# A change to a kernel

A Trainium2 kernel in raw Bass. Each change is traced through the code before it is run; then its result is given, and at the end why.

## The inputs

From the reference program:

~~~python
D_MODEL = 1024
BATCH = 1
SEQ = 512
DEPTH = 1
CHUNK = 64
Q_BLOCK = 128
NORM_EPS = 1e-6
MASK_VALUE = -1e30
TINY = 1e-30
MIX_WIDTH = D_MODEL
HGRN_HEADS = 4
HGRN_WIDTH = MIX_WIDTH // 4
HGRN_KEY_DIM = HGRN_WIDTH // HGRN_HEADS
HGRN_VAL_DIM = HGRN_WIDTH // HGRN_HEADS
POOL_WINDOWS = (2, 4, 8, 16)
POOL_GROUPS = len(POOL_WINDOWS)
POOL_WIDTH = MIX_WIDTH // 4
POOL_GROUP_DIM = POOL_WIDTH // POOL_GROUPS
FOX_HEADS = 8
FOX_WIDTH = MIX_WIDTH // 2
FOX_HEAD_DIM = FOX_WIDTH // FOX_HEADS
IN_WIDTHS = (HGRN_WIDTH, HGRN_WIDTH, HGRN_WIDTH, HGRN_WIDTH,
             POOL_WIDTH, POOL_WIDTH,
             FOX_WIDTH, FOX_WIDTH, FOX_WIDTH, FOX_WIDTH, FOX_HEADS)
IN_WIDTH = int(sum(IN_WIDTHS))
IN_SPLIT_POINTS = tuple(int(v) for v in np.cumsum(IN_WIDTHS)[:-1])
RWKV_HEAD = 64
RWKV_HEADS = D_MODEL // RWKV_HEAD
RWKV_DIM = RWKV_HEADS * RWKV_HEAD
DECAY_LORA = 64
ICLR_LORA = 64
GATE_LORA = 160
GN_EPS = 64e-5
RWKV_COLS = sum(RWKV_SPLIT)
NSA_HEAD = 64
CONV_W = 3
def setup_inputs(seed=0):
    out = dict(first_inputs(seed))
    for name, value in second_inputs(seed + 1).items():
        if name != "x":
            out[name + "_2"] = value
    return out
def setup_inputs(seed=0):
    import zlib
    import numpy as np
    out = dict(_drawn_inputs(seed))
    spreads = {}
    factors = {'rwkv_a0_2': 2.791, 'rwkv_ln_b_2': 4.801, 'cmp_pos_k_2': 8.0, 'ffn_conv_b_2': 4.124}
    for name, (base, spread) in spreads.items():
        noise = np.random.default_rng([zlib.crc32(name.encode()), seed]).standard_normal(out[name].shape)
        drawn = base * np.exp(spread * noise) if base else spread * noise
        out[name] = __import__('jax').numpy.asarray(drawn.astype(out[name].dtype))
    for name, factor in factors.items():
        out[name] = (out[name] * factor).astype(out[name].dtype)
    return out
~~~

## The kernel

This version passes the check below. Parts that the changes do not touch are left out, as marked.

~~~python
import concourse.bass as bass
from concourse import mybir
from contextlib import ExitStack
FP32 = mybir.dt.float32
FP32R = mybir.dt.float32r
ALU = mybir.AluOpType
ACT = mybir.ActivationFunctionType
AX = mybir.AxisListType
P = 128
T = 512
TT = T // P
D = 1024
KT = D // P
DH = 64
# ... lines 15 to 45 left out
N_PCOLS = _pack([("pre_norm", KT), ("mix_pre", KT), ("ffn_pre", KT), ("hgrn_norm", 2), ("pool_scale", 2),
# ... lines 47 to 56 left out
def build_program(nc, d, x_saved, fc_saved, out):
    with ExitStack() as ctx:
        sems = {}
        def sem(name):
            if name not in sems:
                sems[name] = ctx.enter_context(nc.semaphore(name))
            return sems[name]
# ... lines 64 to 66 left out
        par = tensor("par", N_PCOLS)
        stat = tensor("stat", 256)
        start = (nc.sbuf_base + 31) // 32 * 32
        tensor("memory", MEMORY)
# ... lines 71 to 99 left out
        def over(ap, n):
            return ap.unsqueeze(1).broadcast_to([P, n, ap.shape[1]])
        def along(ap, n):
            return ap.unsqueeze(2).broadcast_to([P, ap.shape[1], n])
        def across(col):
            return col.broadcast_to([P, DH])
        ident, head_ones = cst("ident"), cst("head_ones")
# ... lines 107 to 159 left out
        m_gram, m_low, m_blk = view(at, 256), view(at + 256, DH), view(at + 320, DH)
        m_e, m_one = view(at + 384, 2, DH), view(at + 512, DH)
        m_reset = view(at + 576, T)
        at += 1088
        a_r = view(at, 2, TT, 2, P)
        b_h, k_h = view(at + 2048, 2, T), view(at + 3072, 2, T)
        at += 4096
        v_tok, b_tok, k_tok = (view(at + 1024 * n, TT, 256) for n in range(3))
# ... lines 168 to 170 left out
        gram = view(at, TT, 4, 256)
        pw_even, invt, inv, mid = (view(at + 4096 + 1024 * n, TT, 4, DH) for n in range(4))
        pw_odd, pwt = inv, mid
        m_all, s_all, s_part = (view(at + 4096 + 1024 * n, 2, 2, TT, DH) for n in (0, 2, 3))
        s_all = s_all.rearrange("p a b c v -> p (a b c v)").rearrange("p (m n v) -> p m n v", n=2, v=DH)
        ba, br, ka, kr = (gram[:, :, :, n * DH:(n + 1) * DH] for n in range(4))
        r_q, k_q, v_q, lw_q, b_q, pm_q, pi_q, pp_q, av_q, kk_q, t1_q, t2_q = (
            view(1024 * n if n < 4 else at + 1024 * (n - 4), 2, T) for n in range(12))
        x_a, w_a = view(0, TT, 4, P), view(2048, TT, 4, P)
        e_m = [view(2048 + 1024 * m, TT, 4, DH) for m in range(2)]
# ... lines 181 to 184 left out
        v_mid, y_q = (view(1024 * n, TT, 256, of=extra) for n in range(2))
        low = view(2048, TT, 4, DH, of=extra)
        v_by_head = v_mid.rearrange("p c (h v) -> p c h v", v=DH)
        g_q, t3_q = (b_h.rearrange("p n t -> p (n t)"), k_h.rearrange("p n t -> p (n t)"))
        g_q, t3_q = (x.rearrange("p (c x) -> p c x", c=TT) for x in (g_q, t3_q))
# ... lines 190 to 242 left out
        base = {}
# ... lines 244 to 298 left out
        J = {}
        def job(*key):
            J[key] = total[0]
            total[0] += 1
        def twice(q, *kinds):
            for kind in kinds:
                for n in range(2):
                    job(q, kind, n)
        for q in range(4):
# ... lines 308 to 310 left out
            job(q, "k", 1)
            job(q, "r", 0)
            job(q, "ss")
            job(q, "r", 1)
            twice(q, "kk")
            job(q, "v", 0)
            if q:
                twice(q - 1, "out")
            job(q, "v", 1)
            twice(q, "tb", "tk", "low")
            for c in range(TT):
                for x in range(2):
# ... lines 323 to 349 stand in the diff
            twice(q, "s")
            if q < 3:
                job(q + 1, "k", 0)
            twice(q, "y")
            job(q, "st")
        jobs("kcvc", 4)
        twice(3, "out")
        for n in range(8):
            job("q", n)
            for key in ((), ("hidden", 0), ("hidden", 1), ("blocks", 0), ("blocks", 1), ("gates", 0), ("gates", 1), ())[n:n + 1]:
                if key:
                    job(*key)
# ... lines 362 to 381 left out
        def ra(q, kind, n=0):
            return J[q, kind, n]
# ... lines 384 to 390 left out
        def ps(j):
            return bank[bank_use(j)[0]][:, :]
        def wait_full(eng, j):
            b, n = bank_use(j)
            eng.wait_ge(full[b], n + 1)
        def wait_read(eng, j):
            b, n = bank_use(j)
            eng.wait_ge(free[b], n + 1)
        def claim(pe, j):
            b, n = bank_use(j)
            if n:
                pe.wait_ge(free[b], n)
            elif b >= FEW_BANKS:
                pe.wait_ge(sem("hg_taken"), b - FEW_BANKS + 1)
# ... lines 405 to 430 left out
        def tokens(job, w, a, width, rows=D, by_tile=False):
# ... lines 432 to 434 left out
            while k < rows // P:
                nk = min(2 * per_piece, rows // P - k)
                src = w[k * P:(k + nk) * P, a:a + width].rearrange("(k p) c -> p k c", p=P)
# ... lines 438 to 454 left out
        for name, at_ in (("f", 256), ("q", 0), ("ga", 768), ("gb", 1280)):
            first_pair(name, 0, at_)
        tokens(base["p1", "i"], w1, 512, 256)
        for name, at_, pairs in (("gc", 3072, 2), ("u", 1024, 1), ("qc", 1536, 2), ("kc", 2048, 2)):
# ... lines 459 to 510 left out
        def phase_loads(act, name, pairs):
            for dst, src in pairs:
                act.dma_start(dst, src).then_inc(sem("loaded_" + name), 16)
# ... lines 514 to 530 left out
        L_LN = [plan_loads("ln", [(ln_q[:, 0, :], d["g_ln_w"][:, 256 * q:256 * q + 256]),
# ... lines 532 to 586 left out
        def _(sp):
            for i in range(TT):
                sp.dma_start(x_tok[:, i, :], d["x"][i * P:(i + 1) * P, :]).then_inc(x_in[i], 16)
            def load(name, pairs):
                for dst, src in pairs:
                    sp.dma_start(dst, src).then_inc(sem("loaded_" + name), 16)
            for n, loads in enumerate(uses):
# ... lines 594 to 618 left out
                for dst, src in loads:
                    sp.dma_start(dst, src).then_inc(w_loaded[n % RAW_SLOTS], 16)
            for i in range(TT):
                for hf in range(2) if i == TT - 1 else (None,):
                    part = slice(0, D) if hf is None else slice(512 * hf, 512 * hf + 512)
                    sp.wait_ge(sem("result_ready"), i + 1 + (hf or 0))
                    sp.dma_start(out[i * P:(i + 1) * P, part], x_tok[:, i, part]).then_inc(sem("result_out"), 16)
            sp.wait_ge(sem("result_out"), 16 * (TT + 1))
        @block.tensor
        def _(pe):
            def mm(o, w, x, first=True, last=True):
                return pe.matmul(o, w, x, start=first, stop=last)
            def fill(j, ins):
                ins.then_inc(full[bank_use(j)[0]], 1)
            def transposes(j, tiles, width=P):
                claim(pe, j)
                for i, t in enumerate(tiles):
                    ins = pe.transpose(ps(j)[:, i * P:(i + 1) * P], t, ident)
                fill(j, ins)
# ... lines 638 to 647 left out
            def to_channels(j, x, turned=None):
                w = take_piece()
                claim(pe, j)
                for k in range(KT):
                    if turned:
                        wait_read(pe, base[turned] + k)
# ... lines 654 to 656 left out
            def to_tokens(j0, x, width, ready=None, by_tile=False):
                k0, kt = 0, x[0].shape[1]
                while k0 < kt:
                    w = [take_piece()]
                    nk = w[0][0].shape[1]
                    two = by_tile and k0 + 2 * nk == kt
# ... lines 663 to 692 left out
            def attend(name, between=()):
                order = base[name]
                done, quads, quad, probs, pt = ATT[name]
                def scores(s, b):
                    w = (tile_of(s) + 1) * P
                    at_ = b * w if shared(s) else 0
# ... lines 699 to 753 left out
            def level_products(i):
# ... lines 755 to 760 left out
                if LEVELS[i] != 64:
# ... lines 762 to 764 left out
                    for c in range(TT):
                        for n in range(2):
                            at_ = (2 * c + n) * DH
                            for x in range(2):
                                half = slice(x * DH, x * DH + DH)
                                for z in range(2):
                                    tok = slice(c * P + z * DH, c * P + z * DH + DH)
# ... lines 772 to 775 left out
                for pair in range(2):
# ... lines 777 to 779 left out
                    for m in range(4):
                        c, n = 2 * pair + m // 2, m % 2
                        for x in range(2):
                            half = slice(x * DH, x * DH + DH)
                            tok = slice(c * P, (c + 1) * P)
# ... lines 785 to 815 left out
            for n in range(2):
                for c in range(TT):
                    tok = slice(c * P, (c + 1) * P)
# ... lines 819 to 831 left out
            def spread(j, scale, n):
                claim(pe, j)
                for c in range(TT):
                    for x in range(2):
                        at_ = 4 * c + 2 * n + x
# ... lines 837 to 859 left out
            for n in range(3):
                to_channels(base["lora"] + n, h_both, None if n else "n2")
            to_channels(J[0, "k", 0], h_both)
            have(pe, "rwkv")
# ... lines 864 to 885 stand in the diff
                    transposes(J[q, "out", n], [y_q[:, c, n * P:(n + 1) * P] for c in range(TT)])
            def some_channels(j, w, ks):
                for k in ks:
                    ins = mm3(ps(j), [v[:, k, :] for v in w], [v[:, k, :] for v in h_both], k == 0, k == KT - 1)
                return ins
            for q in range(4):
                for kind, half in (("decay", slice(0, 64)), ("a", slice(64, 128))):
                    for n in range(2):
                        j = J[q, kind, n]
                        c0 = (2 * q + n) * P
                        claim(pe, j)
                        fill(j, mm(ps(j), lora_w[half, c0:c0 + P], lo_wa[half, :]))
# ... lines 898 to 908 left out
                fill(J[q, "v", 0], some_channels(J[q, "v", 0], w_v, range(3, KT)))
# ... lines 910 to 913 left out
                for kind, src in (("tb", b_h), ("tk", k_h)):
                    for n in range(2):
                        transposes(J[q, kind, n], [src[:, n, i * P:(i + 1) * P] for i in range(TT)])
                pe.wait_ge(sem("operands_ready"), 2 * (q + 1))
                for x in range(2):
                    claim(pe, J[q, "low", x])
                for c in range(TT):
# ... lines 921 to 929 stand in the diff
                    for x in range(2):
                        claim(pe, J[q, "gram", c, x])
                    for n in range(2):
                        for m, src in enumerate((b_h, k_h)):
# ... lines 934 to 990 stand in the diff
                        tok = slice((2 * g + c) * P, (2 * g + c + 1) * P)
# ... lines 992 to 1021 stand in the diff
                                for z in range(2):
                                    j = J[q, "e", g, z]
                                    for x in range(2):
                                        h = 2 * n + x
                                        ins = mm(ps(j)[both[x], at_:at_ + DH], w_a[both[z], c, h, DH:P],
                                                 b_tok[both[z], c, h * DH:(h + 1) * DH] if m else br[both[z], c, h, :])
                                    if c == 2 * g + 1 and m == 1 and n == 1:
                                        fill(j, ins)
                for z in range(2):
                    claim(pe, J[q, "s", z])
                for c in range(TT):
                    for n in range(2):
                        at_ = P * 2 * n + DH * c
# ... lines 1035 to 1106 left out
            def hidden(m):
# ... lines 1108 to 1110 left out
                for n in range(2):
                    wait_read(pe, base["kcvc"] + 2 * m + n)
# ... lines 1113 to 1205 left out
        def _(act):
# ... lines 1207 to 1212 left out
            def run(o, i, f, **kw):
                return act.activation(o, i, f, **kw)
            def read(j, ins):
                ins.then_inc(free[bank_use(j)[0]], 1)
            def copy_out(j, o, scale=1.0, width=512, parts=slice(0, P)):
                wait_full(act, j)
                read(j, run(o, ps(j)[parts, 0:width], ACT.Copy, scale=scale))
            next_piece = [0]
            def stream_more():
# ... lines 1222 to 1227 left out
                run(hi, raw, ACT.Copy).then_inc(w_hi, 1)
            def stream_to(j, ahead=1):
                while next_piece[0] < min(piece_of[j] + 1 + ahead, len(pieces)):
                    stream_more()
            def hi_of(name, o, i):
                run(o, i, ACT.Copy).then_inc(sem(name + "_hi"), 1)
            def norm_hi(n, gain):
                for k in range(KT):
                    j = base["n%d" % (n + 1)] + k
                    wait_full(act, j)
                    run(h_hi[:, k, :], ps(j), ACT.Copy, scale=params(gain, k)).then_inc(sem("h_hi"), 1)
# ... lines 1239 to 1285 left out
            run(ident_r, ident, ACT.Copy).then_inc(sem("mask_ready"), 1)
# ... lines 1287 to 1293 left out
            for name in P1:
                j = base["p1", name]
                stream_to(j)
                kind, n = name.rstrip("0123456789"), int(name[-1]) if name[-1].isdigit() else 0
# ... lines 1298 to 1346 left out
            for c in range(2):
                act.wait_ge(sem("hg_summed"), c + 1)
                run(hg_o[:, c, :], bank[6 + c][:, :], ACT.Copy).then_inc(sem("hg_taken"), 1)
# ... lines 1350 to 1396 left out
            def to_mix(j, rest):
# ... lines 1398 to 1403 left out
                run(z_pad[:, m % 2, 1:513], ps(j), ACT.Copy)
                read(j, run(z_c[:, m % 2, :], ps(j), ACT.Copy, scale=rest))
            act.wait_ge(sem("rest_ready"), 1)
            for n in range(3):
                to_mix(base["lora"] + n, mu_rest[:, 24 + n:25 + n])
            act.wait_ge(sem("mixed"), 3)
# ... lines 1410 to 1420 stand in the diff
            def y_out(q):
                o = y_q.rearrange("p c (n x v) -> p c n x v", n=2, x=2)
                halves_ = (slice(0, DH), slice(DH, P))
                for x in range(2):
                    j = J[q, "y", x]
                    wait_full(act, j)
                    src = ps(j).rearrange("p (c n v) -> p c n v", c=TT, n=2)
                    if x == 0:
                        ins = run(o[:, :, :, x, :], src, ACT.Copy)
                    else:
                        for z in range(2):
                            ins = run(o[halves_[z], :, :, x, :], src[halves_[1 - z]], ACT.Copy)
# ... lines 1433 to 1439 left out
            for q in range(4):
# ... lines 1441 to 1455 left out
                run(pm_q, b_q, ACT.Exp, bias=stat[:, 32:33], scale=LOG_DECAY).then_inc(sem("decays_ready"), 1)
# ... lines 1457 to 1469 left out
                    act.wait_ge(sem("gates_ready"), q)
                for kind, dst in (("tb", b_tok), ("tk", k_tok), ("tv", v_tok)):
                    for n in range(2):
                        j = J[q, kind, n]
# ... lines 1474 to 1500 stand in the diff
                    stream_to(J[q + 1, "k", 1])
                for x in range(2):
                    wait_read(act, J[q, "y", x])
                run(sq_q, y_q, ACT.Square).then_inc(sem("gn_squared"), 1)
            act.wait_ge(sem("gates_ready"), 4)
            root("gn", 3, stat[:, 56:72], stat[:, 56:72])
            for m, dst in enumerate((xk, xv)):
                for n in range(2):
                    j = base["kcvc"] + 2 * m + n
# ... lines 1510 to 1638 left out
        def _(pool):
            pool_step = sem("pool_step")
            steps = [0]
            def after(ins):
                ins.then_inc(pool_step, 1)
                steps[0] += 1
                pool.wait_ge(pool_step, steps[0])
# ... lines 1646 to 1653 left out
            for c in range(2):
# ... lines 1655 to 1660 left out
                else:
# ... lines 1662 to 1664 left out
                    after(pool.tensor_copy(b[up, 16:528], a[up, 16:528]))
                after(pool.tensor_tensor(b[:, 16:528], b[:, 16:528], inv_count[:, c, :], ALU.mult))
# ... lines 1667 to 1670 left out
            def scale_output(q):
                pool.wait_ge(sem("gates_ready"), q + 1)
                pool.wait_ge(sem("y_scaled"), q + 1)
                after(pool.tensor_tensor(y_q, y_q, g_q, ALU.mult))
                pool.tensor_tensor(y_q, y_q, t3_q, ALU.add).then_inc(sem("rwkv_o_ready"), 1)
# ... lines 1676 to 1699 stand in the diff
                    wait_read(pool, J[q, "tv", n])
                wait_read(pool, J[q, "bonus"])
                v16, t16 = (x.rearrange("p c (h v) -> p (c h) v", v=DH) for x in (v_tok, t3_q))
                after(pool.tensor_tensor(t16, v16, along(bonus, DH), ALU.mult))
                after(pool.tensor_tensor(t3_q, t3_q, over(ln_q[:, 1, :], TT), ALU.add))
                after(pool.tensor_tensor(t3_q, t3_q, g_q, ALU.mult))
                pool.tensor_tensor(g_q, g_q, over(ln_q[:, 0, :], TT), ALU.mult).then_inc(sem("gates_ready"), 1)
            scale_output(3)
        @block.vector
        def _(dve):
# ... lines 1710 to 1715 left out
            def after(step):
                dve.wait_ge(dve_step, step)
            def then(ins):
                after(mark(ins))
            def read(j, ins):
                ins.then_inc(free[bank_use(j)[0]], 1)
            def tt(o, a, b, op):
                return dve.tensor_tensor(o, a, b, op)
# ... lines 1724 to 1735 left out
            def stream_to(j, ahead=1):
                while next_piece[0] < min(piece_of[j] + 1 + ahead, len(pieces)):
                    stream_more()
# ... lines 1739 to 1780 left out
            def attend(name, bias, factor, finish, between=()):
                order = base[name]
                done, quads, _, probs, _ = ATT[name]
                def minimum(s, n):
                    w, j = (tile_of(s) + 1) * P, order["S", s, n]
                    at_ = n // 2 * w if shared(s) else 0
# ... lines 1787 to 1836 left out
            def level_take(i):
# ... lines 1838 to 1850 left out
                for x in range(2):
# ... lines 1852 to 1856 left out
                    for z in range(2):
                        part = slice(z * DH, z * DH + DH)
# ... lines 1859 to 1862 left out
            def state_take(c):
                j = base["hs", c]
                wait_full(dve, j)
                both = over(head_ones, 2)
                p2 = ps(j)[:, 0:256].rearrange("p (n v) -> p n v", n=2)
                if c == 0:
                    read(j, tt(hg_state[:, 0], p2, both, ALU.mult))
                    wait_read(dve, j)
                    ts(stat[:, 34:35], stat[:, 24:25], 1.0).then_inc(sem("hg_states"), 1)
# ... lines 1872 to 1879 left out
            for name in P1:
# ... lines 1881 to 1895 left out
                elif name == "q1":
                    for n in range(2):
                        wait_read(dve, base["p1", f"q{n}"])
                    ts(stat[:, 22:23], q_a[:, 1, 0:1], 1.0).then_inc(sem("silu_done"), 2)
# ... lines 1900 to 1941 left out
            def fox_finish(k, j):
                tiles, tok = slice(2 * (k // TT), 2 * (k // TT) + 2), slice(tile_of(k) * P, (tile_of(k) + 1) * P)
                o = mix_t[:, 4 + 2 * (k // TT):6 + 2 * (k // TT), tok]
                two = ps(j).rearrange("p (m b t) -> p m b t", m=2, b=2)
# ... lines 1946 to 1948 left out
                if k % TT == TT - 1:
                    wait_read(dve, j)
                    ts(stat[:, 161:162], stat[:, 16:17], 1.0).then_inc(sem("mix_ready"), 1)
# ... lines 1952 to 1989 left out
            ts(mu_rest, par[:, at_mu:at_mu + 27], -1.0, 1.0, ALU.mult, ALU.add).then_inc(sem("rest_ready"), 1)
            mixes = [0]
            def mix(j, o, mu):
# ... lines 1993 to 1996 left out
                stt(o, z_pad[:, m % 2, 0:512], mu, z_c[:, m % 2, :], ALU.mult, ALU.add).then_inc(sem("mixed"), 1)
            for n, o in enumerate((lo_wa, lo_g1, lo_g2)):
                mix(base["lora"] + n, o, params("mu_lora", n))
            by_16 = lambda t: t.rearrange("p c (h v) -> p (c h) v", v=DH)
            ms, scale = stat[:, 56:72], stat[:, 72:88]
            def norm_sums(q):
                dve.wait_ge(sem("gn_squared"), q + 1)
                then(dve.reduce_sum(ms, by_16(sq_q), axis=AX.X))
                ts(ms, ms, 1.0 / DH, 64e-5, ALU.mult, ALU.add).then_inc(sem("gn_ms"), 1)
            def norm_scale(q):
                dve.wait_ge(sem("gn_root"), q + 1)
                then(dve.reciprocal(scale, ms))
                tt(by_16(y_q), by_16(y_q), along(scale, DH), ALU.mult).then_inc(sem("y_scaled"), 1)
            def mix_of(q, kind, n):
                o, k = {"r": (r_q, 0), "k": (k_q, 8), "v": (v_q, 16)}[kind]
# ... lines 2012 to 2021 stand in the diff
                mix_of(q, "k", 0)
                stream_to(J[q, "k", 1])
                for n in range(2):
# ... lines 2025 to 2029 left out
                after(m)
# ... lines 2031 to 2074 left out
                for x in range(2):
                    j = J[q, "low", x]
                    wait_full(dve, j)
                    read(j, tt(low[:, :, x:4:2, :], ps(j).rearrange("p (c n s) -> p c n s", c=TT, n=2),
                               m_low.unsqueeze(1).unsqueeze(1).broadcast_to([P, TT, 2, DH]), ALU.mult))
                for c in range(TT):
                    for x in range(2):
                        j = J[q, "gram", c, x]
# ... lines 2083 to 2124 stand in the diff
                    for z in range(2):
                        j = J[q, "e", g, z]
                        wait_full(dve, j)
                        o, e2 = a_r[:, :, two, 1, z * DH:(z + 1) * DH], ps(j).rearrange("p (m n c t) -> p m n c t", m=2, n=2, c=2)
                        tt(o, e2[:, 0], o, ALU.add)
                        read(j, tt(m_all[:, z, :, two, :], e2[:, 1], one, ALU.add))
                for z in range(2):
                    j = J[q, "s", z]
                    wait_full(dve, j)
                    read(j, tt(s_part[:, z].rearrange("p n c v -> p (n c) v"), ps(j).rearrange("p (m v) -> p m v", v=DH),
                               along(last_p[:, z:16:2], DH), ALU.mult))
# ... lines 2136 to 2198 left out
            def block_softmax(i):
# ... lines 2200 to 2208 left out
                tt(s3, s3, along(stat[:, 104:120], 32), ALU.subtract).then_inc(sem("cmp_shifted"), 1)
# ... lines 2210 to 2216 left out
                tt(s3, s3, along(stat[:, 136:152], 32), ALU.mult).then_inc(sem("cmp_probs"), 1)
# ... lines 2218 to 2245 left out
            def nsa_finish(k, j):
                o = nsa_o[:, k // TT, tile_of(k) * P:(tile_of(k) + 1) * P]
                two = ps(j).rearrange("p (m b t) -> p m b t", m=2, b=2)
# ... lines 2249 to 2254 left out
            ts(stat[:, 161:162], stat[:, 16:17], 1.0).then_inc(sem("nsa_o_ready"), 1)
# ... lines 2256 to 2351 left out
    tok = (np.arange(TT)[None, :, None] * P + np.arange(P)[:, None, None]).astype(f)
# ... lines 2353 to 2363 left out
    par = np.zeros((P, N_PCOLS), np.float32)
# ... lines 2365 to 2369 left out
    mu = a["rwkv_mu_2"][0]
# ... lines 2371 to 2419 left out
~~~

## The check

Each version is built for the chip and then run in the instruction-level simulator with its race detector on. The run must end, and the outputs must be finite and agree with the reference within bounds. A version can fail by a data race, a semaphore race, a deadlock, NaN or inf, wrong values, a read of memory that it has not written, or a refusal by the build. The simulator fills memory that was never written with NaN and refuses most reads of bytes that still belong to an earlier tile.

## Change 1, to the kernel above

~~~diff
--- before.py
+++ after.py
@@ -323,27 +323,17 @@
                     job(q, "gram", c, x)
             twice(q, "tv")
             job(q, "bonus")
-            for lev, kinds in enumerate((("pa", "pb"), ("pa", "pb", "pd"), ("pa", "pd"))):
-                for g in range(2):
-                    for kind in kinds:
-                        job(q, kind, g, lev)
+            for kind, lev in (("pa", 0), ("pb", 0), ("g", 0), ("pa", 1), ("pb", 1), ("pd", 1), ("ta", None), ("pa", 2), ("pd", 2),
+                              ("g", 1), ("pd", 3), ("x0", None), ("mu", 0), ("mx", None), ("my", 0), ("mz", None), ("mu", 1),
+                              ("my", 1)):
+                if kind == "g":
+                    job(q, kind, lev)
+                else:
+                    for x in range(2):
+                        job(q, kind, x, *(() if lev is None else (lev,)))
             for g in range(2):
-                job(q, "pd", g, 3)
-                job(q, "x0", g)
-            for g in range(2):
-                job(q, "mx", g)
-                job(q, "mu", g, 0)
-            twice(q, "ta")
-            for g in range(2):
-                job(q, "my", g, 0)
-                job(q, "mz", g)
-            for g in range(2):
-                job(q, "mu", g, 1)
-                job(q, "g", g)
-            for g in range(2):
-                job(q, "my", g, 1)
-            for c in range(TT):
-                job(q, "w", c)
+                for x in range(2):
+                    job(q, "w", g, x)
             for g in range(2):
                 for z in range(2):
                     job(q, "e", g, z)
@@ -864,22 +854,23 @@
             pe.wait_ge(sem("lora_ready"), 1)
             both = (slice(0, DH), slice(DH, P))
             heads = [(n, x, 2 * n + x, both[x]) for n in range(2) for x in range(2)]
-            def pair_of_tiles(j, g, w, x):
-                claim(pe, j)
-                for c in (2 * g, 2 * g + 1):
-                    for h in range(4):
-                        at_ = (4 * (c % 2) + h) * DH
-                        for z in both:
-                            ins = mm(ps(j)[z, at_:at_ + DH], w[z, c, h, :], x[z, c, h, :])
-                fill(j, ins)
-            def turned(j, g, w):
-                claim(pe, j)
-                for c in (2 * g, 2 * g + 1):
-                    for h in range(4):
-                        at_ = (4 * (c % 2) + h) * DH
-                        for z in both:
-                            ins = mm(ps(j)[z, at_:at_ + DH], w[z, c, h, :], ident[z, z])
-                fill(j, ins)
+            def product(kind, w, x, *lev, cross=True, plus=None, plus_for=()):
+                js = [J[(q, kind, n, *lev)] for n in range(2)]
+                for j in js:
+                    claim(pe, j)
+                for c in range(TT):
+                    for n in range(2):
+                        at_ = (2 * c + n) * DH
+                        for par in range(2):
+                            for z in range(2):
+                                rows, o = both[z], ps(js[par])[both[z ^ (par if cross else 0)], at_:at_ + DH]
+                                more = par in plus_for
+                                right = x if x is None else x[rows, c, 2 * n + par, :]
+                                ins = mm(o, w[rows, c, 2 * n + par, :], ident[rows, rows] if x is None else right, True, not more)
+                                if more:
+                                    ins = mm(o, ident[rows, rows], plus[rows, c, 2 * n + par, :], False, True)
+                            if c == TT - 1 and n == 1:
+                                fill(js[par], ins)
             def rwkv_out(q):
                 pe.wait_ge(sem("rwkv_o_ready"), q + 1)
                 for n in range(2):
@@ -921,9 +912,10 @@
                     for n in range(2):
                         at_ = (2 * c + n) * DH
                         for x in range(2):
-                            for z in both:
-                                tok = slice(c * P + z.start, c * P + z.stop)
-                                ins = mm(ps(J[q, "low", x])[z, at_:at_ + DH], a_r[both[x], n, c, 0, z], b_h[both[x], n, tok])
+                            for z in range(2):
+                                tok = slice(c * P + z * DH, c * P + z * DH + DH)
+                                ins = mm(ps(J[q, "low", x])[both[z ^ x], at_:at_ + DH], a_r[both[x], n, c, 0, both[z]],
+                                         b_h[both[x], n, tok])
                             if c == TT - 1 and n == 1:
                                 fill(J[q, "low", x], ins)
                 for c in range(TT):
@@ -934,57 +926,21 @@
                             at_ = 256 * n + P * m
                             for x in range(2):
                                 j = J[q, "gram", c, x]
-                                for z in both:
-                                    tok = slice(c * P + z.start, c * P + z.stop)
-                                    ins = mm(ps(j)[z, at_:at_ + P], src[both[x], n, tok], a_r[both[x], n, c, :, z])
+                                for z in range(2):
+                                    tok = slice(c * P + z * DH, c * P + z * DH + DH)
+                                    w, right = src[both[x], n, tok], a_r[both[x], n, c, :, both[z]]
+                                    if m or x == 0:
+                                        ins = mm(ps(j)[both[z], at_:at_ + P], w, right)
+                                    else:
+                                        for y in range(2):
+                                            ins = mm(ps(j)[both[1 - z ^ y], at_ + DH * y:at_ + DH * y + DH], w, right[:, y, :])
                                 if n == 1 and m == 1:
                                     fill(j, ins)
                 pe.wait_ge(sem("mixed"), 3 + 6 * (q + 1))
                 for n in range(2):
                     transposes(J[q, "tv", n], [v_q[:, n, c * P:(c + 1) * P] for c in range(TT)])
                 by_head(J[q, "bonus"], t1_q)
-                for g in range(2):
-                    pe.wait_ge(sem("powers_started"), 2 * q + g + 1)
-                    for c in (2 * g, 2 * g + 1):
-                        for x in range(2):
-                            wait_read(pe, J[q, "gram", c, x])
-                    pair_of_tiles(J[q, "pa", g, 0], g, ba, pw_even)
-                    pair_of_tiles(J[q, "pb", g, 0], g, pw_even, ba)
-                for g in range(2):
-                    wait_read(pe, J[q, "pa", g, 0])
-                    wait_read(pe, J[q, "pb", g, 0])
-                    pair_of_tiles(J[q, "pa", g, 1], g, pwt, pw_odd)
-                    pair_of_tiles(J[q, "pb", g, 1], g, pw_odd, pwt)
-                    pe.wait_ge(sem("inv_started"), 2 * q + g + 1)
-                    pair_of_tiles(J[q, "pd", g, 1], g, pw_odd, invt)
-                for g in range(2):
-                    wait_read(pe, J[q, "pa", g, 1])
-                    wait_read(pe, J[q, "pb", g, 1])
-                    pair_of_tiles(J[q, "pa", g, 2], g, pwt, pw_even)
-                    wait_read(pe, J[q, "pd", g, 1])
-                    pair_of_tiles(J[q, "pd", g, 2], g, pw_even, invt)
-                pe.wait_ge(sem("v_centred"), q + 1)
-                for g in range(2):
-                    wait_read(pe, J[q, "pa", g, 2])
-                    wait_read(pe, J[q, "pd", g, 2])
-                    pair_of_tiles(J[q, "pd", g, 3], g, pw_odd, invt)
-                    pair_of_tiles(J[q, "x0", g], g, ka, v_by_head)
-                for g in range(2):
-                    wait_read(pe, J[q, "pd", g, 3])
-                    turned(J[q, "mx", g], g, invt)
-                    pe.wait_ge(sem("between_ready"), 4 * q + g + 1)
-                    pair_of_tiles(J[q, "mu", g, 0], g, e_m[0], invt)
-                for n in range(2):
-                    transposes(J[q, "ta", n], [a_r[:, n, c, 0, :] for c in range(TT)])
-                for g in range(2):
-                    wait_read(pe, J[q, "mx", g])
-                    wait_read(pe, J[q, "mu", g, 0])
-                    pair_of_tiles(J[q, "my", g, 0], g, inv, mid)
-                    pair_of_tiles(J[q, "mz", g], g, mid, inv)
-                for g in range(2):
-                    wait_read(pe, J[q, "my", g, 0])
-                    pe.wait_ge(sem("between_ready"), 4 * q + g + 3)
-                    pair_of_tiles(J[q, "mu", g, 1], g, e_m[1], invt)
+                def gates_part(g):
                     j = J[q, "g", g]
                     claim(pe, j)
                     for c in range(2):
@@ -992,30 +948,83 @@
                         mm(ps(j)[:, c * 256:(c + 1) * 256], lo_g1[:, tok], g2_a[:, 256 * q:256 * q + 256], True, False)
                         ins = mm(ps(j)[:, c * 256:(c + 1) * 256], lo_g2[:, tok], g2_b[:, 256 * q:256 * q + 256], False, True)
                     fill(j, ins)
+                def settled(kind, *lev):
+                    for x in range(2):
+                        wait_read(pe, J[(q, kind, x, *lev)])
+                pe.wait_ge(sem("powers_started"), q + 1)
+                for c in range(TT):
+                    for x in range(2):
+                        wait_read(pe, J[q, "gram", c, x])
+                product("pa", ba, pw_even, 0)
+                product("pb", pw_even, ba, 0)
+                gates_part(0)
+                settled("pa", 0)
+                settled("pb", 0)
+                product("pa", pwt, pw_odd, 1)
+                product("pb", pw_odd, pwt, 1)
+                pe.wait_ge(sem("inv_started"), q + 1)
+                product("pd", pw_odd, invt, 1, plus=invt, plus_for=(1,))
+                for x in range(2):
+                    claim(pe, J[q, "ta", x])
+                for c in range(TT):
+                    for n in range(2):
+                        at_ = (2 * c + n) * DH
+                        for x in range(2):
+                            for z in range(2):
+                                ins = mm(ps(J[q, "ta", x])[both[z ^ x], at_:at_ + DH], a_r[both[x], n, c, 0, both[z]],
+                                         ident[both[x], both[x]])
+                            if c == TT - 1 and n == 1:
+                                fill(J[q, "ta", x], ins)
+                settled("pa", 1)
+                settled("pb", 1)
+                product("pa", pwt, pw_even, 2)
+                settled("pd", 1)
+                product("pd", pw_even, invt, 2, plus=invt, plus_for=(1,))
+                gates_part(1)
+                settled("pa", 2)
+                settled("pd", 2)
+                product("pd", pw_odd, invt, 3, plus=invt, plus_for=(1,))
+                pe.wait_ge(sem("v_centred"), q + 1)
+                product("x0", ka, v_by_head)
+                settled("pd", 3)
+                pe.wait_ge(sem("between_ready"), 2 * q + 1)
+                product("mu", e_m[0], invt, 0)
+                product("mx", invt, None)
+                settled("mu", 0)
+                settled("mx")
+                product("my", inv, mid, 0, plus=invt, plus_for=())
+                product("mz", mid, inv, cross=False, plus=inv, plus_for=())
+                settled("my", 0)
+                pe.wait_ge(sem("between_ready"), 2 * q + 2)
+                product("mu", e_m[1], invt, 1)
+                settled("mu", 1)
+                settled("mz")
+                product("my", inv, mid, 1)
+                settled("my", 1)
+                settled("x0")
+                settled("ta")
                 for g in range(2):
-                    wait_read(pe, J[q, "mu", g, 1])
-                    wait_read(pe, J[q, "mz", g])
-                    pair_of_tiles(J[q, "my", g, 1], g, inv, mid)
-                for n in range(2):
-                    wait_read(pe, J[q, "ta", n])
-                for c in range(TT):
-                    if c % 2 == 0:
-                        wait_read(pe, J[q, "my", c // 2, 1])
-                        wait_read(pe, J[q, "x0", c // 2])
-                    j = J[q, "w", c]
-                    claim(pe, j)
-                    for h in range(4):
-                        for z in both:
-                            ins = mm(ps(j)[z, h * P:(h + 1) * P], invt[z, c, h, :], x_a[z, c, h, :])
-                    fill(j, ins)
+                    for x in range(2):
+                        claim(pe, J[q, "w", g, x])
+                    for c in range(2):
+                        for n in range(2):
+                            at_ = (2 * c + n) * P
+                            for x in range(2):
+                                j = J[q, "w", g, x]
+                                for z in range(2):
+                                    h = 2 * n + x
+                                    ins = mm(ps(j)[both[z ^ x], at_:at_ + P], invt[both[z], 2 * g + c, h, :],
+                                             x_a[both[z], 2 * g + c, h, :])
+                                if c == 1 and n == 1:
+                                    fill(j, ins)
                 for kind in ("tb", "tk"):
                     for n in range(2):
                         wait_read(pe, J[q, kind, n])
                 for g in range(2):
                     for z in range(2):
                         claim(pe, J[q, "e", g, z])
+                    settled("w", g)
                     for c in (2 * g, 2 * g + 1):
-                        wait_read(pe, J[q, "w", c])
                         for m in range(2):
                             for n in range(2):
                                 at_ = 256 * m + P * n + DH * (c % 2)
@@ -1410,11 +1419,9 @@
             run(lo_wa[0:64, :], lo_wa[0:64, :], ACT.Tanh)
             run(lo_g1, lo_g1, ACT.Sigmoid)
             run(lo_g2, lo_g2, ACT.Sigmoid).then_inc(sem("lora_ready"), 1)
-            def to_heads(j, o, n=DH):
+            def to_parity(j, o, x):
                 wait_full(act, j)
-                read(j, run(o, ps(j)[:, 0:512].rearrange("p (h x) -> p h x", x=n), ACT.Copy))
-            def to_pair(j, g, o):
-                copy_out(j, o[:, 2 * g:2 * g + 2].rearrange("p c h x -> p (c h x)"))
+                read(j, run(o[:, :, x:4:2, :], ps(j).rearrange("p (c n v) -> p c n v", c=TT, n=2), ACT.Copy))
             def rwkv_out(q):
                 for n in range(2):
                     copy_out(J[q, "out", n], oa_t[:, 2 * q + n, :])
@@ -1474,27 +1481,31 @@
                         wait_full(act, j)
                         read(j, run(dst[:, :, n * P:(n + 1) * P],
                                     ps(j).rearrange("p (c x) -> p c x", c=TT), ACT.Copy))
-                for lev in range(3):
-                    for g in range(2):
-                        to_pair(J[q, "pa", g, lev], g, pw_even if lev == 1 else pw_odd)
-                    if lev == 0:
-                        stream_to(ra(q + 1, "k") if q < 3 else base["kcvc"])
+                to_parity(J[q, "pa", 0, 0], pw_odd, 0)
+                to_parity(J[q, "pb", 0, 0], pwt, 0)
+                copy_out(J[q, "g", 0], g_q[:, 0:2, :].rearrange("p c x -> p (c x)"))
+                stream_to(ra(q + 1, "k") if q < 3 else base["kcvc"])
+                to_parity(J[q, "pa", 0, 1], pw_even, 0)
+                to_parity(J[q, "pb", 0, 1], pwt, 0)
+                to_parity(J[q, "pd", 1, 1], invt, 1)
+                for x in range(2):
+                    to_parity(J[q, "ta", x], x_a[:, :, :, DH:P], x)
+                to_parity(J[q, "pa", 0, 2], pw_odd, 0)
+                to_parity(J[q, "pd", 1, 2], invt, 1)
+                copy_out(J[q, "g", 1], g_q[:, 2:4, :].rearrange("p c x -> p (c x)"))
+                to_parity(J[q, "pd", 1, 3], invt, 1)
+                for x in range(2):
+                    to_parity(J[q, "x0", x], x_a[:, :, :, 0:DH], x)
+                to_parity(J[q, "mu", 0, 0], mid, 0)
+                to_parity(J[q, "mx", 0], inv, 0)
+                to_parity(J[q, "mx", 1], inv, 1)
+                phase_loads(act, "ln", L_LN[q])
+                for x in range(2):
+                    to_parity(J[q, "mu", x, 1], mid, x)
                 for g in range(2):
-                    to_heads(J[q, "x0", g], x_a[:, 2 * g:2 * g + 2, :, 0:DH].rearrange("p c h v -> p (c h) v"))
-                for g in range(2):
-                    to_pair(J[q, "mx", g], g, inv)
-                    to_pair(J[q, "mu", g, 0], g, mid)
-                for n in range(2):
-                    j = J[q, "ta", n]
+                    j = J[q, "w", g, 0]
                     wait_full(act, j)
-                    read(j, run(x_a[:, :, 2 * n:2 * n + 2, DH:P],
-                                ps(j).rearrange("p (c x k) -> p c x k", c=TT, x=2), ACT.Copy))
-                phase_loads(act, "ln", L_LN[q])
-                for g in range(2):
-                    to_pair(J[q, "mu", g, 1], g, mid)
-                    copy_out(J[q, "g", g], g_q[:, 2 * g:2 * g + 2, :].rearrange("p c x -> p (c x)"))
-                for c in range(3):
-                    copy_out(J[q, "w", c], w_a[:, c].rearrange("p h x -> p (h x)"))
+                    read(j, run(w_a[:, 2 * g:2 * g + 2, 0:4:2, :], ps(j).rearrange("p (c n v) -> p c n v", c=2, n=2), ACT.Copy))
                 y_out(q)
                 if q < 3:
                     mix_of(q + 1, "k", 0)
@@ -1676,24 +1687,25 @@
             for q in range(4):
                 if q:
                     scale_output(q - 1)
-                def part(t, g):
-                    return t[:, 2 * g:2 * g + 2].rearrange("p c h x -> p (c h) x")
+                both = (slice(0, DH), slice(DH, P))
                 for x in range(2):
                     wait_read(pool, J[q, "low", x])
+                whole = lambda t: t.rearrange("p c h v -> p (c h) v")
+                pool.tensor_tensor(whole(pw_even), whole(low), over(m_blk, 16), ALU.mult).then_inc(sem("powers_started"), 1)
+                one = m_one.unsqueeze(1).unsqueeze(1).broadcast_to([P, 2, 2, DH])
                 for g in range(2):
-                    pool.tensor_tensor(part(pw_even, g), part(low, g), over(m_blk, 8), ALU.mult).then_inc(
-                        sem("powers_started"), 1)
-                for g in range(2):
+                    two = slice(2 * g, 2 * g + 2)
                     for c in (2 * g, 2 * g + 1):
                         for x in range(2):
                             wait_read(pool, J[q, "gram", c, x])
-                        ins = pool.tensor_tensor(invt[:, c], ba[:, c], over(m_one, 4), ALU.add)
-                    ins.then_inc(sem("inv_started"), 1)
+                    after(pool.tensor_tensor(invt[:, two, 0:4:2, :], ba[:, two, 0:4:2, :], one, ALU.add))
+                    for z, half in enumerate(both):
+                        after(pool.tensor_tensor(invt[both[1 - z], two, 1:4:2, :], ba[half, two, 1:4:2, :], one[half], ALU.add))
+                pool.tensor_copy(stat[0:1, 251:252], stat[0:1, 251:252]).then_inc(sem("inv_started"), 1)
                 wait_full(pool, J[q, "tv", 1])
                 for m in range(2):
-                    for g in range(2):
-                        pool.tensor_tensor(part(e_m[m], g), part(low, g), over(m_e[:, m, :], 8), ALU.mult).then_inc(
-                            sem("between_ready"), 1)
+                    pool.tensor_tensor(whole(e_m[m]), whole(low), over(m_e[:, m, :], 16), ALU.mult).then_inc(
+                        sem("between_ready"), 1)
                 have(pool, "ln", q + 1)
                 for n in range(2):
                     wait_read(pool, J[q, "g", n])
@@ -2012,10 +2024,15 @@
                 if (q, kind, n) == (0, "k", 0):
                     dve.wait_ge(x_out, 16)
                 mix(J[q, kind, n], o[:, n, :], params("mu_rkv", k + 2 * q + n))
-            def sum_into(j, g, t):
+            def by_parity(j):
+                return ps(j).rearrange("p (c n v) -> p c n v", c=TT, n=2)
+            def sum_into(j, t, x):
                 wait_full(dve, j)
-                o = t[:, 2 * g:2 * g + 2].rearrange("p c h x -> p (c h x)")
-                read(j, tt(o, o, ps(j), ALU.add))
+                o = t[:, :, x:4:2, :]
+                read(j, tt(o, o, by_parity(j), ALU.add))
+            def to_parity(j, t, x):
+                wait_full(dve, j)
+                read(j, dve.tensor_copy(t[:, :, x:4:2, :], by_parity(j)))
             stream_to(ra(0, "k"))
             for q in range(4):
                 next_k = ra(q + 1, "k") if q < 3 else base["kcvc"]
@@ -2083,42 +2100,41 @@
                         wait_full(dve, j)
                         read(j, tt(gram[:, c, x:4:2, :], ps(j).rearrange("p (n s) -> p n s", n=2), over(m_gram, 2),
                                    ALU.mult))
-                def transposed_power(g, lev):
-                    j = J[q, "pb", g, lev]
-                    wait_full(dve, j)
-                    read(j, dve.tensor_copy(pwt[:, 2 * g:2 * g + 2].rearrange("p c h x -> p (c h x)"), ps(j)))
                 j = J[q, "bonus"]
                 wait_full(dve, j)
                 read(j, dve.tensor_copy(bonus, ps(j)[:, 0:16]))
-                for g in range(2):
-                    transposed_power(g, 0)
+                to_parity(J[q, "pa", 1, 0], pw_odd, 1)
+                to_parity(J[q, "pb", 1, 0], pwt, 1)
                 for n in range(2):
                     wait_read(dve, J[q, "tv", n])
                 then(dve.reduce_sum(stat[:, 36:52], by_16(v_tok), axis=AX.X))
                 then(ts(stat[:, 36:52], stat[:, 36:52], -1.0 / DH))
+                to_parity(J[q, "pa", 1, 1], pw_even, 1)
+                to_parity(J[q, "pb", 1, 1], pwt, 1)
+                dve.wait_ge(sem("inv_started"), q + 1)
+                sum_into(J[q, "pd", 0, 1], invt, 0)
+                to_parity(J[q, "pa", 1, 2], pw_odd, 1)
+                wait_read(dve, J[q, "pd", 0, 1])
+                sum_into(J[q, "pd", 0, 2], invt, 0)
+                tt(by_16(v_mid), by_16(v_tok), along(stat[:, 36:52], DH), ALU.add).then_inc(sem("v_centred"), 1)
+                wait_read(dve, J[q, "pd", 0, 2])
+                sum_into(J[q, "pd", 0, 3], invt, 0)
+                stream_to(next_k)
+                to_parity(J[q, "mu", 1, 0], mid, 1)
+                wait_read(dve, J[q, "pd", 0, 3])
+                wait_read(dve, J[q, "pd", 1, 3])
+                for x in range(2):
+                    sum_into(J[q, "my", x, 0], invt, x)
+                for x in range(2):
+                    wait_read(dve, J[q, "mx", x])
+                    sum_into(J[q, "mz", x], inv, x)
+                for x in range(2):
+                    wait_read(dve, J[q, "my", x, 0])
+                    sum_into(J[q, "my", x, 1], invt, x)
                 for g in range(2):
-                    transposed_power(g, 1)
-                    dve.wait_ge(sem("inv_started"), 2 * q + g + 1)
-                    sum_into(J[q, "pd", g, 1], g, invt)
-                tt(by_16(v_mid), by_16(v_tok), along(stat[:, 36:52], DH), ALU.add).then_inc(sem("v_centred"), 1)
-                for g in range(2):
-                    wait_read(dve, J[q, "pd", g, 1])
-                    sum_into(J[q, "pd", g, 2], g, invt)
-                stream_to(next_k)
-                for g in range(2):
-                    wait_read(dve, J[q, "pd", g, 2])
-                    sum_into(J[q, "pd", g, 3], g, invt)
-                for g in range(2):
-                    wait_read(dve, J[q, "pd", g, 3])
-                    sum_into(J[q, "my", g, 0], g, invt)
-                    wait_read(dve, J[q, "mx", g])
-                    sum_into(J[q, "mz", g], g, inv)
-                for g in range(2):
-                    wait_read(dve, J[q, "my", g, 0])
-                    sum_into(J[q, "my", g, 1], g, invt)
-                j = J[q, "w", 3]
-                wait_full(dve, j)
-                read(j, dve.tensor_copy(w_a[:, 3].rearrange("p h x -> p (h x)"), ps(j)))
+                    j = J[q, "w", g, 1]
+                    wait_full(dve, j)
+                    read(j, dve.tensor_copy(w_a[:, 2 * g:2 * g + 2, 1:4:2, :], ps(j).rearrange("p (c n v) -> p c n v", c=2, n=2)))
                 one = m_one.unsqueeze(1).unsqueeze(1).broadcast_to([P, 2, 2, DH])
                 for g in range(2):
                     two = slice(2 * g, 2 * g + 2)
~~~

### Trace

1. The hunks in order, without judgement.
 - Job table: per-pair jobs (`pa`, `pb`, `pd`, `mx`, `mu`, `my`, `mz`, `x0`) become per-parity jobs keyed `(q, kind, x, lev)`. `g` moves earlier. The `w` jobs become `job(q, "w", g, x)`.
 - PE helpers: `pair_of_tiles` and `turned` become `product`, which sends odd heads to the opposite partition half and can add `plus` through `ident`.
 - PE `low` and `gram`: for odd heads, the `low` and `ba` outputs change halves.
 - PE chain: a new order, `gates_part`, `settled`, an inlined `ta`, and `w` by `(g, x)`.
 - ACT: `to_parity` replaces `to_heads`/`to_pair`. It takes parity 0 of `pa`, `pb` and `mu` 0, parity 1 of `pd` (into `invt`), `ta`, `x0`, `mx`, both parities of `mu` 1, and `w` parity 0.
 - Pool: whole-tile `pw_even` and `e_m`, `invt` with a half change for odd heads, and a self-copy of `stat[0:1, 251:252]` that signals `inv_started`.
 - DVE: `sum_into(j, t, x)`, `to_parity`, and `w` parity 1.

2. Job count and order. The old count is 14+4+4+2+4+4+2+4 = 38. The new list gives sixteen paired kinds (32), two `g` jobs and four `w` jobs, again 38. PE claims pa0, pb0, g0, pa1, pb1, pd1, ta, pa2, pd2, g1, pd3, x0, mu0, mx, my0, mz, mu1, my1, w, e, which is the table order. ACT and DVE read their shares in increasing job order. `bank_use` is left out. No cycle appears in the printed order.

3. Do the halves of odd heads agree? Let U mean block z on its own half and F the opposite half.
 - `low` goes to `both[z ^ x]`, so it is F. `both[1 - z ^ y]` parses as `(1-z)^y`, so `ba` (y=0) is F and `br` is U. `ka` and `kr` are U.
 - `pw_even` comes from `low` and is F. Products pa0 and pb0 on F operands give U. Products pa1 and pb1 on U give F. Product pa2 on F gives U.
 - Pool writes `invt[both[1 - z], ...]` from `ba[half, ...]`, so `invt` starts U. pd1 (U×U) gives F, pd2 (F×F) gives U, pd3 (U×U) gives F. Each adds the old `invt` through `plus_for=(1,)`, and ACT copies the sum.
 - x0 (U×U) is F and ta is F. mu0 (F×F) is U and mx is U. my0 is F and is added to F. mz with `cross=False` stays U and is added to U. mu1 is U and my1 is F.
 - w multiplies `invt` F by `x_a` F and gives U, which matches `br` and `b_tok` in the e products.
 The layout closes.

4. Do two row tiles write one bank and quadrant? For fixed `par`, `product` uses rows `both[z]` and output `both[z ^ par]`, so z=0 and z=1 land on different halves. The two parities use different jobs. The `plus` matmul uses the same rows as the matmul before it and accumulates into the same columns with start False. The clearing by the first matmul of a later column touches only finished columns. In `low`, `gram` and `ta` each job has one row half, `both[x]`. This closes by the bank-and-quadrant rule of the Trainium skill's PSUM page.

5. Is early `g_q` safe over `b_h`? ACT copies g0 after its full count. The last printed PE reads of `b_h` (`tb`, `low`, `gram`) are issued before g0, and the TensorE page states that matmuls complete in program order. This closes for the printed readers.

6. In-place chains. `pwt` is rewritten by pb1 after pa1 and pb1 have read it. ACT takes parity 0 only after `fill(js[0])`, and the later parity-1 matmuls read other columns. `pw_odd` is rewritten by pa2 after pd1 on PE. `inv` over `pw_odd` follows pd3. `mid` over `pwt` follows pa2. mu1 overwrites `mid` after my0 and mz. DVE waits for `pd` 3 of both parities before my0, and for `mx` before mz. `x_a` over `r_q`/`k_q` is written after the bonus matmul; whatever other engines read there stands in lines left out. The printed chains close.

7. Semaphore targets. `powers_started` has one increment per q against `q + 1`. `inv_started` has one against `q + 1`. `between_ready` has two against `2q+1` and `2q+2`. These close. The new signal copies `stat[0:1, 251:252]` onto itself. Who writes column 251 first? No printed line does, and the start of the program is left out, so this stays open.

8. The `w` waits. Jobs are made by `for g ...: for x ...: job(q, "w", g, x)`, so the third key is the pair of tiles and the fourth is the parity. The helper is `def settled(kind, *lev)` with `wait_read(pe, J[(q, kind, x, *lev)])`, so its loop variable fills the third key. Does `settled("w", g)` name the right jobs?
 - q=0, g=0: it waits on `J[0,"w",0,0]` and `J[0,"w",1,0]`. These are pair 0 parity 0 and pair 1 parity 0, both read by ACT.
 - q=0, g=1: it waits on `J[0,"w",0,1]` and `J[0,"w",1,1]`, both read by DVE.
 All keys exist, so the program builds without a key error. All four jobs were filled before the e loop, so nothing hangs there.
 The e products for g=0 read `w_a[both[z], c, h, DH:P]` for c=0,1 and `h = 2 * n + x`, including h=1 and h=3. Those columns are written by DVE: `dve.tensor_copy(w_a[:, 2 * g:2 * g + 2, 1:4:2, :], ...)` for `J[0,"w",0,1]`. The wait for that job comes only at g=1, after the g=0 e matmuls have been issued.

9. Does something else order that DVE copy before PE's read? `settled("my", 1)`, x0 and ta precede the w matmuls and so precede the copy. The `tb`/`tk` waits concern earlier jobs. ACT's two w copies wait for PE fills, not for DVE. `claim(pe, J[q, "e", 0, z])` waits on the earlier user of each e bank. The w(0,1) job lies three places before e(0,0) and four before e(0,1). With `bank[6 + c]` showing eight banks, a ring would not reuse w(0,1)'s bank there, though the mapping is left out. DVE issues the w(0,1) copy after its my1 sums and gives no other signal that PE awaits. PE therefore reads columns that DVE may still be writing: a read after write without an order. The neighbouring chain calls `settled("pa", 0)` and the like are right, because those jobs have parity third.

10. The same mismatch at middle and last trips. For q=1, g=0 waits on `w(0,0)` and `w(1,0)`; for q=3 the keys differ only in q. Every q has the gap, so the race does not depend on the first trip. For g=1 the two pair-1 copies are covered, parity 0 by the earlier wait and parity 1 by the later one.

11. Operand legality of Pool's half change: `ba[half]` and `one[half]` share a start, and the output starts on the other half. The GPSIMD page gives each core its own 16 partitions for ordinary work; the Trainium skill does not say whether a shifted output is refused. ACT already shifts halves in `y_out`, but that is another engine. All these operands are in SBUF. This remains a lesser risk.

12. Weighing. The swapped keys in `settled("w", g)` leave PE's reads of odd-head `w_a` for tiles 0 and 1 unordered with DVE's copy, on every schedule as far as the printed lines show. Values may happen to be right, but a race detector compares orderings. The open points are the untraced column 251 and Pool's shifted output, either of which would show earlier if real; neither is established. The forecast is a data race on `w_a`.

Verdict before the run: it fails with a data race (chance of passing: 7 in 100).

### Result

The version read memory that it had not written, or went out of bounds.

~~~text
RuntimeError: Attempt to read data for sbuf tensor stat (id: 8) accessed memory that's uninitialized
~~~

## Trying a fix

The message names a read of unwritten bytes in `stat`, id 8, but no column. Step 7 left open who first writes column 251. Pool's new `pool.tensor_copy(stat[0:1, 251:252], stat[0:1, 251:252])` reads its own destination at q=0, and no printed line writes it earlier, so this is very likely the read that failed. A repair must signal `inv_started` once per q, after all six `invt` additions, without such an operand. The last addition can carry the increment itself: `after` has already waited for the other five, so no scratch column is needed. Separately, step 8's swapped keys hold: `settled("w", 0)` omits `J[q, "w", 0, 1]`, whose DVE copy fills odd heads that the first e products read. That wait must name pair g and both parities.

~~~diff
--- before.py
+++ after.py
@@ -1024,5 +1024,6 @@
                     for z in range(2):
                         claim(pe, J[q, "e", g, z])
-                    settled("w", g)
+                    for x in range(2):
+                        wait_read(pe, J[q, "w", g, x])
                     for c in (2 * g, 2 * g + 1):
                         for m in range(2):
@@ -1701,6 +1702,9 @@
                     after(pool.tensor_tensor(invt[:, two, 0:4:2, :], ba[:, two, 0:4:2, :], one, ALU.add))
                     for z, half in enumerate(both):
-                        after(pool.tensor_tensor(invt[both[1 - z], two, 1:4:2, :], ba[half, two, 1:4:2, :], one[half], ALU.add))
-                pool.tensor_copy(stat[0:1, 251:252], stat[0:1, 251:252]).then_inc(sem("inv_started"), 1)
+                        ins = pool.tensor_tensor(invt[both[1 - z], two, 1:4:2, :], ba[half, two, 1:4:2, :], one[half], ALU.add)
+                        if g == 1 and z == 1:
+                            ins.then_inc(sem("inv_started"), 1)
+                        else:
+                            after(ins)
                 wait_full(pool, J[q, "tv", 1])
                 for m in range(2):
~~~

Pool no longer touches column 251. `inv_started` still rises once per q, and its increment follows the waits on the other five additions. The four `w` jobs are filled before the e loop, so waiting for both parities of pair g should not block. PE's wait on `inv_started` precedes the `g` 1 job that Pool later awaits, which orders the next reuse of `invt`. The remaining risk is a reused region or bank whose other users stand in left-out lines, or a wrong value hidden so far. Chance of passing: 77 in 100.

The patched version failed with a data race.

~~~text
RaceCondition: Serialization hazard (Pool instruction with Q7 core 0 reading SBUF partitions 64-79 then Pool instruction with Q7 core 4 reading SBUF partitions 64-79): the earlier instruction is Pool instruction #30 and engine Pool is only synchronized with Pool instructions through #29 when the current instruction issues; two Q7 cores both reading, or both writing, the same 16 SBUF partitions at the same time can corrupt data and hang the Pool engine (seen on trn2 hardware). Make the Pool engine wait for the earlier instruction's completion before it issues the current one.
Earlier instruction:
[cut]
~~~

### A second try, on top of the first

The uninitialized read is gone, so the first cause held, but the patch fell short: it took the `after` wait from the last `invt` addition. The message, cut after `Earlier instruction:`, names Pool instruction #30, whose core 0 reads partitions 64-79, with Pool synchronized only through #29. The addition with z=1 fits: it reads `ba[half]` from partition 64, and cores are counted from the operand's start, so core 0 takes 64-79. The next Pool compute in the printed lines writes `e_m[0]` from all of `low`, starting at partition 0, where core 4 takes 64-79. `wait_full(pool, J[q, "tv", 1])` does not supply that completion. Pool must wait for the last addition before `e_m`; `inv_started` reaching `q + 1` is exactly that completion. The other five half or even additions keep `after`.

~~~diff
--- before.py
+++ after.py
@@ -1705,4 +1705,5 @@
                         if g == 1 and z == 1:
                             ins.then_inc(sem("inv_started"), 1)
+                            pool.wait_ge(sem("inv_started"), q + 1)
                         else:
                             after(ins)
~~~

Each q gives `inv_started` one increment, from the very instruction that Pool then waits for, so the target `q + 1` is reached without help from another engine and adds no cycle. PE and DVE wait on the same count as before. All shifted additions are then complete before Pool's next operand starts at partition 0. A later race or a wrong value in left-out lines could still appear, since the run stopped at this message. Chance of passing: 82 in 100.

The patched version passed the check.

The run confirms the patched version as a whole; it was not run on a chip. The signal and Pool's wait cure the read and the core hazard, and restore the wait that `after` gave the last addition. The first try was wrong that the `g` 1 job orders the next reuse of `invt`: PE still reads `invt` after that job, up to the `w` products. That job orders PE's wait before the next increment of `inv_started`; the reuse of `invt` follows PE's reads because Pool waits for the next q's `gram` jobs, which PE fills after `w`. No run tested the `w` waits alone or showed their race, so that hunk rests on the printed code, with `bank_use` left out.

## Why change 1 failed

A signal that needs no data is best carried by the instruction whose completion it reports. The check refuses unwritten memory, and a self-copy counts as a read. Before the change `inv_started` hung on the `invt` additions themselves, so no scratch column was involved.

The second message followed from the first patch, not from the change as written, which put `after` on every addition. The Trainium skill's GPSIMD page says that consecutive Pool instructions are no barrier between Q7 cores. Cores count from the operand's start partition, so a product starting at partition 0 must wait for an addition that starts at 64. Before the change those Pool operands all started at partition 0.

On a chip this copy would move one stale element onto itself, and no printed line uses that column. For this fault only the checker objects (not run).

The trace in hindsight. Step 7 asked "Who writes column 251 first? No printed line does", then left it open. Step 12 said of its open points "neither is established" and forecast the race, although it granted that column 251 "would show earlier if real". Pool reaches the copy at q = 0 before PE passes `pe.wait_ge(sem("inv_started"), q + 1)`, so before any `w` product. The printed code gave a hint: other instructions that only carry a signal read one column and write another, as in `ts(stat[:, 34:35], stat[:, 24:25], 1.0)`, while this one read its own destination.

The gap of steps 8 to 10 stands in the printed code, but neither failing run showed it; the patched version waits there for both parities of pair g. Step 11 asked whether the shifted output is legal. The simulator accepted it; what mattered was the shifted start of the inputs, which moves the Q7 cores and needs a wait before the next product from partition 0.

To carry over. When a change adds a dummy instruction only to carry a semaphore increment, find who first wrote its source bytes; a self-copy of a scratch column counts as a read, and it can fail before a later race is met. When the increment moves to a real instruction, keep the wait that instruction had, unless something else makes Pool wait for its completion before Pool next touches the same partitions.
